# A change to a kernel

A Trainium2 kernel in raw Bass. Each change is traced through the code before it is run; then its result is given, and at the end why.

## The inputs

From the reference program:

~~~python
D_MODEL = 1024
BATCH = 1
SEQ = 2048
DEPTH = 1
DEC_BATCH = 1
DEC_SEQ = 32
PAST_LEN = 128
CHUNK = 64
POOL_WIDTH = D_MODEL // 2
POOL_GROUPS = 4
POOL_GROUP_DIM = POOL_WIDTH // POOL_GROUPS
POOL_WINDOWS = (2, 4, 8, 16)
POOL_HIST = max(POOL_WINDOWS) - 1
GMLP_WIDTH = D_MODEL // 2
GMLP_HEADS = 4
GMLP_HEAD_DIM = GMLP_WIDTH // GMLP_HEADS
GMLP_CHUNK = 128
N_BRANCH = 2
IN_COLS = POOL_WIDTH + 2 * GMLP_WIDTH + N_BRANCH * D_MODEL
N_GROUPS = 4
EXPERTS_PER_GROUP = 4
N_EXPERTS = N_GROUPS * EXPERTS_PER_GROUP
TOP_K = 2
D_EXPERT = D_MODEL // 2
DISPATCH_BLOCK = 256
EPS = 1e-6
kernel_name = "hybrid_pool_gmlp_hmoe_stream_step"
_drawn_inputs = setup_inputs
def setup_inputs(seed: int = 0) -> dict:
    key = jax.random.key(seed)
    ks = jax.random.split(key, 24)
    f32 = jnp.float32
    nrm = lambda k, s, sc: jax.random.normal(k, s, f32) * sc
    return {
        "x_prompt": nrm(ks[0], (BATCH, SEQ, D_MODEL), 1.0),
        "x_sample": nrm(ks[1], (DEC_BATCH, DEC_SEQ, D_MODEL), 1.0),
        "state_pool": nrm(ks[2], (DEPTH, DEC_BATCH, POOL_HIST, POOL_WIDTH), 0.5),
        "g_mix": 1.0 + nrm(ks[3], (DEPTH, D_MODEL), 0.02),
        "w_in": nrm(ks[4], (DEPTH, D_MODEL, IN_COLS), D_MODEL ** -0.5),
        "w_pool": nrm(ks[5], (DEPTH, POOL_GROUPS, POOL_GROUP_DIM, POOL_GROUP_DIM), POOL_GROUP_DIM ** -0.5),
        "pool_scale": 1.0 + nrm(ks[6], (DEPTH, POOL_WIDTH), 0.1),
        "g_v": 1.0 + nrm(ks[7], (DEPTH, GMLP_WIDTH), 0.02),
        "w_spatial": nrm(ks[8], (DEPTH, GMLP_HEADS, GMLP_CHUNK, GMLP_CHUNK), GMLP_CHUNK ** -0.5),
        "b_spatial": 1.0 + nrm(ks[9], (DEPTH, GMLP_HEADS, GMLP_CHUNK), 0.1),
        "w_up_pool": nrm(ks[10], (DEPTH, POOL_WIDTH, D_MODEL), POOL_WIDTH ** -0.5),
        "w_up_gmlp": nrm(ks[11], (DEPTH, GMLP_WIDTH, D_MODEL), GMLP_WIDTH ** -0.5),
        "w_out": nrm(ks[12], (DEPTH, D_MODEL, D_MODEL), D_MODEL ** -0.5),
        "g_ffn": 1.0 + nrm(ks[13], (DEPTH, D_MODEL), 0.02),
        "w_group": nrm(ks[14], (DEPTH, D_MODEL, N_GROUPS), D_MODEL ** -0.5),
        "b_group": nrm(ks[15], (DEPTH, N_GROUPS), 0.01),
        "w_router": nrm(ks[16], (DEPTH, D_MODEL, N_EXPERTS), D_MODEL ** -0.5),
        "b_router": nrm(ks[17], (DEPTH, N_EXPERTS), 0.01),
        "w_gate": nrm(ks[18], (DEPTH, N_EXPERTS, D_MODEL, D_EXPERT), D_MODEL ** -0.5),
        "w_up": nrm(ks[19], (DEPTH, N_EXPERTS, D_MODEL, D_EXPERT), D_MODEL ** -0.5),
        "w_down": nrm(ks[20], (DEPTH, N_EXPERTS, D_EXPERT, D_MODEL), D_EXPERT ** -0.5),
        "g_final": 1.0 + nrm(ks[21], (D_MODEL,), 0.02),
    }
def setup_inputs(seed=0):
    import zlib
    import numpy as np
    out = dict(_drawn_inputs(seed))
    spreads = {}
    factors = {'g_v': 2.829, 'g_ffn': 2.739, 'b_group': 8.0, 'b_router': 6.377, 'g_final': 2.745}
    for name, (base, spread) in spreads.items():
        noise = np.random.default_rng([zlib.crc32(name.encode()), seed]).standard_normal(out[name].shape)
        drawn = base * np.exp(spread * noise) if base else spread * noise
        out[name] = __import__('jax').numpy.asarray(drawn.astype(out[name].dtype))
    for name, factor in factors.items():
        out[name] = (out[name] * factor).astype(out[name].dtype)
    return out
~~~

## The kernel

This version passes the check below. Parts that the changes do not touch are left out, as marked.

~~~python
from contextlib import ExitStack
import concourse.bass as bass
from concourse import mybir
F32 = mybir.dt.float32
F32R = mybir.dt.float32r
BF16 = mybir.dt.bfloat16
I32 = mybir.dt.int32
U32 = mybir.dt.uint32
ALU = mybir.AluOpType
ACT = mybir.ActivationFunctionType
AX = mybir.AxisListType.X
P = 128
D = 1024
KD = D // P
SEQ = 2048
SAMPLE = 32
HALF = 512
# ... lines 18 to 20 left out
GROUP = 512
TPG = GROUP // P
NPROMPT = SEQ // GROUP
NT = SEQ // P + 1
NG, EPG = 4, 4
NE = NG * EPG
BPE = (SEQ + SAMPLE + P - 1) // P
NSLOT = NE * BPE
MINBLK = 2
# ... lines 30 to 35 stand in the diff
SPLITS_ACT = SPLITS - 1
LAST = NPROMPT - 1
WIDE = GROUP + SAMPLE
def products(nc, out, pairs):
    n = len(pairs)
    last = None
    for i, ((lh, ll), (rh, rl)) in enumerate(pairs):
        nc.tensor.matmul(out, lh, rh, start=(i == 0), stop=False)
        nc.tensor.matmul(out, lh, rl, start=False, stop=False)
        last = nc.tensor.matmul(out, ll, rh, start=False, stop=(i == n - 1))
    return last
def tiles_of(g):
# ... lines 48 to 51 left out
    return sum(len(tiles_of(q)) for q in range(g))
# ... lines 53 to 71 left out
def wait_apart(eng, s, value, passed):
    eng.wait_ge(s, value)
    eng.sem_inc(passed, 1)
# ... lines 75 to 79 left out
        self.rows, self.rows2 = tiles_of(g), tiles_of(g + 1)
        self.nt, self.nt2 = len(self.rows), len(self.rows2)
        self.first, self.first2 = tiles_before(g), tiles_before(g + 1)
# ... lines 83 to 99 left out
def build(nc, x_prompt, x_sample, state_pool, g_mix, w_in, w_pool, pool_scale, g_v, w_spatial, b_spatial,
          w_up_pool, w_up_gmlp, w_out, g_ffn, w_group, b_group, w_router, b_router, w_gate, w_up, w_down,
          g_final, y_prompt, y_sample, new_pool_prompt, new_pool_sample, new_v):
    outer = ExitStack()
    def sem(name):
        return outer.enter_context(nc.semaphore(name))
    def tiles(stack):
        def sb(name, shape, dt=F32):
            return stack.enter_context(nc.sbuf_tensor(name, shape, dt))
# ... lines 109 to 115 stand in the diff
        running = keep("running", [P, NE])
        iota16 = keep("iota16", [P, NE])
        blk_tab = keep("blk_tab", [P, 2 * NE], I32)
        gate_in, up_in, gf_in = sem("gate_in"), sem("up_in"), sem("gf_in")
        psum = [outer.enter_context(nc.psum_tensor(f"bank{b}", [P, 512], F32)) for b in range(8)]
        with ExitStack() as early:
            raw_gu = tiles(early)("raw_gate_up", [P, 2 * KD, HALF])
            gf = tiles(early)("gf", [P, D])
# ... lines 124 to 130 stand in the diff
    w_in, w_out = v["w_in"], v["w_out"]
    h_dram, hn_dram, slot_dram = v["h_dram"], v["hn_dram"], v["slot_dram"]
    bankA = [psum[5], psum[6]]
    bankR, bankC = psum[4], psum[7]
    bankV = [*psum[0:4], bankC]
    stack = ExitStack()
    with stack:
        sb = v["tiles"](stack)
# ... lines 139 to 141 left out
            s1 = v["tiles"](shared)
# ... lines 143 to 154 left out
        S = sb("S", [P, 4, WIDE])
        S_flat = S[:, :, :].rearrange("p a n -> p (a n)")
# ... lines 157 to 180 left out
        half_neg = sb("half_neg", [P, 1])
        TM = TPG + 1
        ss = sb("ss", [P, 3 * TM])
        ms = sb("ms", [P, 3 * TM])
        rs = sb("rs", [P, 3 * TM])
        VC, HC = TM, 2 * TM
# ... lines 187 to 189 left out
        inside = sb("inside", [P, TM, NG])
        el = sb("el", [P, TM, NE])
        gidx = sb("gidx", [P, TM])
        mask = sb("mask", [P, 2, TM, NE])
        msum = sb("msum", [P, TM, NE])
        rank = sb("rank", [P, TM, NE])
        pen = sb("pen", [P, TM, NG])
# ... lines 197 to 207 stand in the diff
        high7 = sb("high7", [P, 2, TM], I32)
        const_in, const_tr, const_ok, setup, dve_setup = (sem(s) for s in (
            "const_in", "const_tr", "const_ok", "setup", "dve_setup"))
        gmix_in, gv_in, tri_ok = sem("gmix_in"), sem("gv_in"), sem("tri_ok")
        x_first = [sem(f"x_first{t}") for t in range(TM)]
        passed_pool, passed_dve = sem("passed_pool"), sem("passed_dve")
# ... lines 214 to 273 left out
        def full(eng, ph, *key):
            b, q = ph.use(*key)
            eng.wait_ge(a_full[b], q + 1)
            return b
        def freed(eng, ph, *key):
            b, q = ph.use(*key)
            eng.wait_ge(a_free[b], q + 1)
        def panel_done(eng, ph, i):
# ... lines 282 to 290 left out
            elif i in (14, 16, 18):
                eng.wait_ge(half_used, 3 * ph.g + 2 + (i - 14) // 2)
                return
            elif i in (15, 17):
                eng.wait_ge(o_full, 2 * ph.first + (1 if i == 15 else 2) * ph.nt)
                return
            elif i == 19:
                eng.wait_ge(v_full, ph.first2 + ph.nt2)
                return
            else:
# ... lines 301 to 307 stand in the diff
        def _(sp):
            consts = [
                (wp_raw, v["w_pool"][0].rearrange("g c d -> c g d")),
                (wsp_raw, v["w_spatial"][0].rearrange("h i j -> i h j")),
                (bsp[:, :, :].rearrange("p h i -> p (h i)"),
                 v["b_spatial"].rearrange("a h i -> a (h i)").broadcast_to([P, HALF])),
                (gffn[:, :], v["g_ffn"].broadcast_to([P, D])),
# ... lines 315 to 321 left out
            def early_loads(i):
                if i == 0:
                    for t in range(TPG):
                        sp.dma_start(xb[:, t, :], x_prompt[0, t * P:(t + 1) * P, :]).then_inc(x_first[t], 16)
                        if t == 0:
                            sp.dma_start(gmix[:, :], v["g_mix"].broadcast_to([P, D])).then_inc(gmix_in, 16)
                    load_panel(PhaseOne(-1), 0)
                else:
                    sp.dma_start(xrow(TPG)[0:SAMPLE, :], x_sample[0, :, :]).then_inc(x_first[TPG], 16)
# ... lines 331 to 354 left out
            def body(ph):
# ... lines 356 to 376 left out
                if not ph.next:
                    panel_done(sp, ph, 12)
                    for k0, w, landed in ((0, v["w_gate"], v["gate_in"]), (KD, v["w_up"], v["up_in"])):
                        sp.dma_start(v["raw_gu"][:, k0:k0 + KD, :], w[0, 0].rearrange("(k p) f -> p k f", p=P))\
                            .then_inc(landed, 16)
                    store_h(ph, range(ph.nt))
            passes(body)
            sp.wait_ge(v_out, 16)
            sp.wait_ge(h_out, 16 * NT)
            for s in range(3):
                sp.wait_ge(hn_out[s], 16 * stores_of_hn(NPROMPT, s))
            for c, out in ((0, v["new_pool_prompt"]), (1, v["new_pool_sample"])):
                sp.wait_ge(hist_ok, c + 1)
                sp.dma_start(out[0, 0, :, :], histT[1:16, c, :]).then_inc(hist_out, 16)
            sp.wait_ge(hist_out, 32)
        @block.gpsimd
        def _(pool):
            nc.gpsimd.memset(state, 0.0).then_inc(setup, 1)
            nc.gpsimd.memset(half_neg[:, :], -0.5).then_inc(setup, 1)
# ... lines 396 to 401 stand in the diff
                           allow_small_or_imprecise_dtypes=True).then_inc(setup, 1)
            nc.gpsimd.iota(tok_all[:, :], pattern=[[P, NT]], base=0, channel_multiplier=1).then_inc(setup, 1)
            nc.gpsimd.memset(lg[:, :, 4:8], NEG).then_inc(setup, 1)
            nc.gpsimd.memset(running[:, :], 0.0).then_inc(setup, 1)
            nc.gpsimd.memset(msum[:, :, :], 0.0).then_inc(setup, 1)
            pool.wait_ge(setup, N_SETUP - 2)
            nc.gpsimd.affine_select(out=ident[:, :], in_=ones[:, :], compare_op=ALU.is_equal, fill=0.0, base=0,
                                    pattern=[[-1, P]], channel_multiplier=1).then_inc(setup, 1)
            nc.gpsimd.affine_select(out=upper[:, :], in_=ones[:, :], compare_op=ALU.is_gt, fill=0.0, base=0,
                                    pattern=[[1, P]], channel_multiplier=-1).then_inc(setup, 1)
            pool.dma_start(slot_dram.rearrange("(p n) o -> p n o", p=P), empty).then_inc(scattered, 16)
            for rows in (h_dram, hn_dram):
                pool.dma_start(rows[SEQ + SAMPLE:SEQ + SAMPLE + P, :], zero_rows).then_inc(spare_out, 16)
            def rsqrt(ms_sem, value, rows, col, done):
                pool.wait_ge(ms_sem, value)
                nc.gpsimd.tensor_tensor(rs[0:rows, col:col + 1], ms[0:rows, col:col + 1], half_neg[0:rows, :],
                                        ALU.pow).then_inc(done, 1)
            def scatter(ph):
                pool.wait_ge(dest_ok, ph.g + 1)
                wait_apart(pool, scattered, 16 + 32 * ph.first, passed_pool)
                for t in range(ph.nt):
                    r = ph.rows[t]
                    for c in range(2):
                        nc.gpsimd.indirect_dma_start(
                            out=slot_dram,
                            out_offset=bass.IndirectOffsetOnAxis(ap=dest[0:r, c, t:t + 1], axis=0),
                            in_=pay[0:r, c, t, :], in_offset=None).then_inc(scattered, 16)
            def body(ph):
# ... lines 430 to 440 left out
                if ph.pro:
                    pool.wait_ge(const_in, 16 * N_CONST)
                    nc.gpsimd.affine_select(out=wsp_raw, in_=wsp_raw, compare_op=ALU.is_ge, fill=0.0, base=0,
                                            pattern=[[0, 4], [-1, P]], channel_multiplier=1).then_inc(tri_ok, 1)
# ... lines 445 to 456 left out
        def _(act):
# ... lines 458 to 477 left out
            def squares_of_x(ph, tiles):
                if ph.nt2 and not ph.pro:
                    act.wait_ge(x_in, 16 * (ph.g + 1))
                for t in tiles:
# ... lines 482 to 486 left out
                    nc.scalar.activation(junk[0:r, :], xrow(t)[0:r, :], ACT.Square,
                                         accum_out=ss[0:r, t:t + 1]).then_inc(x_ss, 1)
            def body(ph):
# ... lines 490 to 541 left out
                if not ph.pro:
# ... lines 543 to 547 left out
                    for t in range(ph.nt):
# ... lines 549 to 552 left out
                        nc.scalar.activation(junk[0:r, :], h(t)[0:r, :], ACT.Square,
                                             accum_out=ss[0:r, HC + t:HC + t + 1]).then_inc(h_ss, 1)
# ... lines 555 to 560 left out
                for t in range(max(ph.nt, ph.nt2)):
                    if t < ph.nt2:
                        r = ph.rows2[t]
                        act.wait_ge(v_full, first2 + t + 1)
                        nc.scalar.activation(junk[0:r, 0:HALF], bankV[t][0:r, :], ACT.Square,
                                             accum_out=ss[0:r, VC + t:VC + t + 1]).then_inc(v_ss, 1)
# ... lines 567 to 606 left out
                def pa_high(m):
                    if m == 0 and not ph.pro:
                        act.wait_ge(h_out, 16 * (first + ph.nt))
                    for s, (lo_, hi_) in enumerate(ph.segs2):
                        b = full(act, ph, "pm", m, s)
                        nc.scalar.activation(pa[0][:, m, lo_:hi_], bankA[b][:, 0:hi_ - lo_], ACT.Copy,
                                             scale=pscale[:, m:m + 1]).then_inc(pa_hi, 1)
# ... lines 614 to 628 left out
        def _(dve):
            tt, ts, stt = nc.vector.tensor_tensor, nc.vector.tensor_scalar, nc.vector.scalar_tensor_tensor
            lo = lambda out, x, hi: tt(out, x, hi.bitcast(F32), ALU.subtract)
# ... lines 632 to 659 left out
            def mean(ss_sem, value, rows, col, width, done):
                dve.wait_ge(ss_sem, value)
                ts(ms[0:rows, col:col + 1], ss[0:rows, col:col + 1], 1.0 / width, EPS, ALU.mult, ALU.add)\
                    .then_inc(done, 1)
# ... lines 664 to 673 left out
            def rows_of_x(ph, t):
                r, num = ph.rows2[t], ph.first2 + t
                for c in range(2):
                    b = full(dve, ph, "x", t, c)
                    dve.wait_ge(xT_hi, 2 * num + c + 1)
                    lo(xT[1][:, 4 * c:4 * c + 4, t * P:t * P + r],
                       bankA[b][:, :].rearrange("p (k i) -> p k i", k=4)[:, :, 0:r],
                       xT[0][:, 4 * c:4 * c + 4, t * P:t * P + r]).then_inc(a_free[b], 1)
# ... lines 682 to 804 left out
            def place(ph):
# ... lines 806 to 836 left out
                for r, span in ph.spans():
                    stt(dest_f[0:r, :, span], low7[0:r, :, span], float(NSLOT), high7[0:r, :, span],
                        ALU.mult, ALU.add)
                    nc.vector.reciprocal(parts[0:r, 0, span], parts[0:r, 0, span])
                wait_apart(dve, scattered, 16 + 32 * ph.first, passed_dve)
                dve.drain()
                for r, span in ph.spans():
# ... lines 844 to 851 stand in the diff
                        last = stt(dest[0:r, c, span], rec[0:r, span, c], float(BPE), dest_f[0:r, c, span],
                                   ALU.mult, ALU.add)
                last.then_inc(dest_ok, 1)
            def body(ph):
# ... lines 856 to 860 left out
                else:
                    for i in range(2):
                        split(ph, i + 1)
                        for m in (2 * i, 2 * i + 1):
# ... lines 865 to 872 left out
                            lo(pb[1][:, m, 0:n], t1[:, 0:n], pb[0][:, m, 0:n]).then_inc(pb_ok, 1)
# ... lines 874 to 956 left out
        def _(pe):
# ... lines 958 to 973 left out
            def rows_of_x(ph, t):
                r, num = ph.rows2[t], ph.first2 + t
                pe.wait_ge(x_scaled, num + 1)
                for c in range(2):
                    b = take(ph, "x", t, c)
                    for k in range(4):
                        last = nc.tensor.transpose(bankA[b][:, k * P:k * P + r],
                                                   xrow(t)[0:r, (4 * c + k) * P:(4 * c + k + 1) * P],
                                                   ident[0:r, 0:r])
                    last.then_inc(a_full[b], 1)
# ... lines 984 to 987 left out
            def chunk(ph, i, c, name, m, src, ks, segs):
                wh_, wl_ = start_panel(ph, i)
                cols = slice(c * P, (c + 1) * P)
# ... lines 991 to 995 left out
            def token_major(ph, i, t, src, k0, rows, n_acc):
                wh_, wl_ = start_panel(ph, i)
                view = lambda w: w[:, :, :].rearrange("p (k a) n -> p k (a n)", a=2)
                cols = slice(t * P, t * P + rows)
# ... lines 1000 to 1028 left out
            def count(ph):
# ... lines 1030 to 1041 left out
            def spatial(ph, t):
                r = ph.rows2[t]
                pe.wait_ge(vn_ok, ph.first2 + t + 1)
                for hd in range(4):
                    cols = slice(hd * P, (hd + 1) * P)
# ... lines 1047 to 1132 left out
def phase_three(nc, v):
    sem, psum, ident, running, iota16 = (v[k] for k in ("sem", "psum", "ident", "running", "iota16"))
    blk_tab, hn_dram, slot_dram, h_dram = v["blk_tab"], v["hn_dram"], v["slot_dram"], v["h_dram"]
    raw_gu, gate_in, up_in = v["raw_gu"], v["gate_in"], v["up_in"]
    bankG, bankU, bankY = psum[0], psum[1:3], psum[3:5]
    bankX, bankH = psum[5:7], [psum[7], psum[0]]
    stack = ExitStack()
    with stack:
        sb = v["tiles"](stack)
        sb("place_of_raw_gate_up_and_gf", [P, 2 * KD * HALF + D])
        raw_d = sb("raw_d", [P, KH, D])
        gu = [sb("gu_hi", [P, 2 * KD, HALF], F32R), sb("gu_lo", [P, 2 * KD, HALF], F32R)]
        dn = [sb("dn_hi", [P, KH, D], F32R), sb("dn_lo", [P, KH, D], F32R)]
        x = sb("x_rows", [P, D])
        xT = [sb("ex_hi", [P, KD, P], F32R), sb("ex_lo", [P, KD, P], F32R)]
# ... lines 1148 to 1159 stand in the diff
        sums = [sb("sums0", [P, NE]), sb("sums1", [P, NE])]
        passed_pool = sem("passed_pool3")
# ... lines 1162 to 1168 stand in the diff
        ex_hi, ex_lo = sem("ex_hi"), sem("ex_lo")
        g_done, u1_done, sg_ok, hid_ok = (sem(n) for n in ("g_done", "u1_done", "sg_ok", "hid_ok"))
        gu_done = sem("gu_done")
# ... lines 1172 to 1181 stand in the diff
                if peel:
                    per_block(e, lo, lo, True)
                with eng.Fori(lo + 1 if peel else lo, hi) as j:
                    per_block(e, lo, j)
        with nc.Block() as block:
            @block.sync
            def _(sp):
                def load(e):
                    view = lambda w: w[0, bass.ds(e, 1), :, :].rearrange("a (k p) f -> p (a k) f", p=P)
                    sp.wait_ge(e_lo, SPLITS * e + (KD - SPLITS))
                    sp.dma_start(raw_gu[:, 0:KD, :], view(v["w_gate"])).then_inc(gate_in, 16)
                    sp.wait_ge(e_lo, SPLITS * e + (2 * KD - SPLITS))
                    sp.dma_start(raw_gu[:, KD:2 * KD, :], view(v["w_up"])).then_inc(up_in, 16)
                    sp.wait_ge(e_lo, SPLITS * e)
                    sp.dma_start(raw_d[:, :, :], view(v["w_down"])).then_inc(down_in, 16)
                sp.dma_start(v["gf"][:, :], v["g_final"].rearrange("(a n) -> a n", a=1).broadcast_to([P, D]))\
                    .then_inc(v["gf_in"], 16)
                sp.wait_ge(x_rows_in, 16)
                sp.dma_start(raw_d[:, :, :], v["w_down"][0, 0].rearrange("(k p) f -> p k f", p=P)).then_inc(down_in, 16)
                with sp.Fori(1, NE) as e:
# ... lines 1202 to 1267 stand in the diff
                    act.wait_ge(gate_in, 16 * e + 16)
# ... lines 1269 to 1277 stand in the diff
                            return
                        if k == 0:
                            act.wait_ge(down_in, 16 * e + 16)
# ... lines 1281 to 1287 stand in the diff
                    act.wait_ge(th_done, 2 * j + 1)
                    nc.scalar.activation(hT[0][:, 0:2, :], bankH[0][:, 0:2 * P].rearrange("p (k i) -> p k i", k=2),
                                         ACT.Copy).then_inc(hT_hi, 1)
# ... lines 1291 to 1306 stand in the diff
                copy = nc.vector.tensor_copy
                lo_half = lambda out, a, hi: tt(out, a, hi.bitcast(F32), ALU.subtract)
                for b in bankY:
                    last = nc.vector.memset(b[:, :], 0.0)
                last.then_inc(y_done, 1)
                ts(blk_i[:, :], running[:, :], float(P - 1), None, ALU.add)
# ... lines 1313 to 1327 left out
                copy(blk_tab[:, 0:NE], blk_f[:, :]).then_inc(tab_ok, 1)
                nc.vector.memset(sums[0][:, 0:1], 0.0).then_inc(hT_lo, 1)
                nc.vector.memset(sums[0][:, 1:2], 0.0).then_inc(gu_done, 1)
                def rows_low(count):
                    for c in range(2):
                        dve.wait_ge(ex_hi, count + c)
# ... lines 1334 to 1345 stand in the diff
                def hidden_low(c):
                    lo_half(hT[1][:, 2 * c:2 * c + 2, :], bankH[c][:, 0:2 * P].rearrange("p (k i) -> p k i", k=2),
                            hT[0][:, 2 * c:2 * c + 2, :]).then_inc(hT_lo, 1)
                def per_block(e, lo, j, first=False):
                    def down(k):
# ... lines 1351 to 1356 stand in the diff
                    dve.wait_ge(u1_done, j + 1)
                    tt(hid[:, 0:256], bankU[0][:, 0:256], sg[:, 0:256], ALU.mult).then_inc(hid_ok, 1)
                    down(0)
                    dve.wait_ge(hT_hi, 2 * j + 1)
# ... lines 1361 to 1366 stand in the diff
                        rows_low(2 * j + 3)
                    dve.wait_ge(hT_hi, 2 * j + 2)
                    hidden_low(1)
                    down(3)
# ... lines 1371 to 1376 stand in the diff
                    pe.wait_ge(x_rows_in, count)
                    for c in range(2):
                        for k in range(4):
                            last = nc.tensor.transpose(bankX[c][:, k * P:(k + 1) * P],
                                                       x[:, (4 * c + k) * P:(4 * c + k + 1) * P], ident[:, :])
                    last.then_inc(x_tr, 1)
# ... lines 1383 to 1393 left out
                def per_block(e, lo, j, first=False):
                    early = 5 if first else 0
                    up = lambda c, k: accumulate(bankU[c][:, 0:256], xT, k, gu, KD + k,
                                                 slice(c * 256, (c + 1) * 256), k, KD)
                    pe.wait_ge(ex_lo, 2 * j + 2)
                    pe.wait_ge(hT_lo, 2 * j + 1)
                    for k in range(KD):
                        pe.wait_ge(e_lo, SPLITS * e + k + 1)
                        last = accumulate(bankG[:, :], xT, k, gu, k, slice(0, HALF), k, KD)
                    last.then_inc(g_done, 1)
                    for k in range(KD):
                        pe.wait_ge(e_lo, SPLITS * e + KD + k + 1)
                        last = up(0, k)
                        if k < early:
                            up(1, k)
                    last.then_inc(u1_done, 1)
                    for k in range(early, KD):
                        last = up(1, k)
                        if k == (6 if first else 4):
                            pe.wait_ge(hid_ok, 2 * j + 1)
# ... lines 1414 to 1420 stand in the diff
                        if k == 2:
                            pe.wait_ge(hT_lo, 2 * j + 3)
                        for half in range(2):
                            last = accumulate(bankY[half][:, :], hT, k, dn, k, slice(half * HALF, (half + 1) * HALF),
                                              k, KH)
                        if k == 0:
                            pe.wait_ge(hid_ok, 2 * j + 2)
# ... lines 1428 to 1504 stand in the diff
_OUTS = [(1, SEQ, D), (1, SAMPLE, D), (1, 1, HIST, HALF), (1, 1, HIST, HALF), (1, 1, SAMPLE, HALF)]
def kernel(**inputs):
    import numpy as np
# ... lines 1508 to 1520 left out
~~~

## The check

Each version is built for the chip and then run in the instruction-level simulator with its race detector on. The run must end, and the outputs must be finite and agree with the reference within bounds. A version can fail by a data race, a semaphore race, a deadlock, NaN or inf, wrong values, a read of memory that it has not written, or a refusal by the build. The simulator fills memory that was never written with NaN and refuses most reads of bytes that still belong to an earlier tile.

## Change 1, to the kernel above

~~~diff
--- before.py
+++ after.py
@@ -30,6 +30,8 @@
 MAXBLK = (2 * (SEQ + SAMPLE)) // P + MINBLK * NE
 EPS = 1e-6
 NEG = -3.0e38
+FIELDS = 3
+NOWHERE = 1 << 20
 NPAN = 22
 PRE = 4
 SPLITS = 20
@@ -109,7 +111,7 @@
         return sb
     h_dram = nc.dram_tensor("h_rows", [SEQ + SAMPLE + P, D], F32).ap()
     hn_dram = nc.dram_tensor("hn_rows", [SEQ + SAMPLE + P, D], F32).ap()
-    slot_dram = nc.dram_tensor("slot_table", [P * NSLOT, 2], I32).ap()
+    slot_dram = nc.dram_tensor("slot_table", [P * NSLOT, FIELDS], I32).ap()
     with outer:
         keep = tiles(outer)
         ident = keep("ident", [P, P])
@@ -124,7 +126,6 @@
         shared = dict(locals())
         phase_one(nc, shared)
         phase_three(nc, shared)
-        phase_four(nc, shared)
 def phase_one(nc, v):
     sem, psum, ident, running, iota16 = (v[k] for k in ("sem", "psum", "ident", "running", "iota16"))
     x_prompt, x_sample = v["x_prompt"], v["x_sample"]
@@ -197,11 +198,12 @@
         rec = sb("rec", [P, TM, 2])
         exps = sb("exps", [P, TM, NG + 1])
         parts = sb("parts", [P, 2, TM])
-        pay = sb("pay", [P, 2, TM, 2], I32)
+        pay = sb("pay", [P, 2, TM, FIELDS], I32)
         dest_f = sb("dest_f", [P, 2, TM])
         dest = sb("dest", [P, 2, TM], I32)
         tok_all = sb("tok_all", [P, NT], I32)
-        empty = S_flat[:, D:D + 2 * NSLOT].rearrange("p (n o) -> p n o", o=2).bitcast(I32)
+        sample_all = sb("sample_all", [P, NT], I32)
+        empty = S_flat[:, D:D + FIELDS * NSLOT].rearrange("p (n o) -> p n o", o=FIELDS).bitcast(I32)
         zero_rows = S_flat[:, 0:D]
         histT = xb[0:16, 0:2, 0:HALF]
         low7 = sb("low7", [P, 2, TM], I32)
@@ -301,7 +303,7 @@
                 b, q = ph.use("a", 2 * (i - 20) + 1, len(ph.segs2) - 1)
             eng.wait_ge(a_full[b], q + 1)
         N_CONST = 10
-        N_SETUP = 13
+        N_SETUP = 16
         block_stack = ExitStack()
         block = block_stack.enter_context(nc.Block())
         @block.sync
@@ -396,6 +398,10 @@
             nc.gpsimd.memset(ones[:, :], 1.0).then_inc(setup, 1)
             nc.gpsimd.memset(zero_rows, 0.0).then_inc(setup, 1)
             nc.gpsimd.memset(empty[:, :, 1:2], 0).then_inc(setup, 1)
+            nc.gpsimd.memset(empty[:, :, 2:3], NOWHERE).then_inc(setup, 1)
+            nc.gpsimd.memset(sample_all[:, 0:NT - 1], NOWHERE).then_inc(setup, 1)
+            nc.gpsimd.iota(sample_all[:, NT - 1:NT], pattern=[[0, 1]], base=0, channel_multiplier=1)\
+                .then_inc(setup, 1)
             nc.gpsimd.iota(empty[:, :, 0:1], pattern=[[0, NSLOT], [0, 1]], base=SEQ + SAMPLE, channel_multiplier=1)\
                 .then_inc(setup, 1)
             nc.gpsimd.iota(iota16[:, :], pattern=[[1, NE]], base=0, channel_multiplier=0,
@@ -844,8 +850,9 @@
                     weight = pay[0:r, :, span, 1:2].rearrange("p c t o -> p c (t o)").bitcast(F32)
                     column = ph.token_column(span.start)
                     for c in range(2):
-                        nc.vector.tensor_copy(pay[0:r, c, span, 0:1].rearrange("p t o -> p (t o)"),
-                                              tok_all[0:r, column:column + span.stop - span.start])
+                        for field, table in ((0, tok_all), (2, sample_all)):
+                            nc.vector.tensor_copy(pay[0:r, c, span, field:field + 1].rearrange("p t o -> p (t o)"),
+                                                  table[0:r, column:column + span.stop - span.start])
                     nc.vector.tensor_copy(weight[:, 0, :], parts[0:r, 0, span])
                     tt(weight[:, 1, :], parts[0:r, 0, span], second(r, span), ALU.mult)
                     for c in range(2):
@@ -1148,12 +1155,18 @@
         sg = sb("sg", [P, HALF])
         hid = sb("hid", [P, HALF])
         hT = [sb("hT_hi", [P, KH, P], F32R), sb("hT_lo", [P, KH, P], F32R)]
-        y = sb("y_rows", [P, D])
-        slots = sb("slots", [P, NSLOT, 2], I32)
-        idx = sb("idx", [P, 2], I32)
-        idx_1 = sb("idx_1", [P, 2], I32)
-        idx_2 = sb("idx_2", [P, 2], I32)
-        idx_out = sb("idx_out", [P, 2], I32)
+        h_rows = sb("h_of_block", [P, D])
+        z = sb("z_rows", [P, D])
+        final = sb("final_rows", [P, D])
+        sq = sb("sq_junk", [P, D], BF16)
+        ssz = sb("ssz", [P, 1])
+        msz = sb("msz", [P, 1])
+        rsz = sb("rsz", [P, 1])
+        half_neg = sb("half_neg3", [P, 1])
+        slots = sb("slots", [P, NSLOT, FIELDS], I32)
+        idx = sb("idx", [P, FIELDS], I32)
+        idx_h = sb("idx_h", [P, FIELDS], I32)
+        idx_y = sb("idx_y", [P, FIELDS], I32)
         spare = sb("spare", [P, 2])
         blk_f = sb("blk_f", [P, NE])
         blk_i = sb("blk_i", [P, NE], I32)
@@ -1162,7 +1175,7 @@
         tab_ok = sem("tab_ok")
         down_in = sem("down_in")
         spare_ok = sem("spare_ok")
-        moved = sem("moved")
+        moved_h, moved_y = sem("moved_h"), sem("moved_y")
         e_hi, e_lo = sem("e_hi"), sem("e_lo")
         idx_ok, x_rows_in = sem("idx_ok"), sem("x_rows_in")
         x_tr = sem("x_tr")
@@ -1172,10 +1185,15 @@
         th_done, hT_hi = sem("th_done"), sem("hT_hi")
         hT_lo = sem("hT_lo")
         y_done = sem("y_done")
-        y_read = sem("y_read")
-        y_out = sem("y_out")
-        def experts(eng, per_expert, per_block, peel=False):
-            with eng.Fori(0, NE) as e:
+        slots_in, h_rows_in = sem("slots_in"), sem("h_rows_in")
+        z_ok, z_ss, z_ms, z_rs, final_ok = (sem(n) for n in ("z_ok", "z_ss", "z_ms", "z_rs", "final_ok"))
+        z_out, prompt_out, sample_out = sem("z_out"), sem("prompt_out"), sem("sample_out")
+        def experts(eng, per_expert, per_block, peel=False, skip_first=False):
+            if skip_first:
+                hi = eng.value_load(blk_tab[0:1, NE:NE + 1], min_val=MINBLK, max_val=MAXBLK)
+                with eng.Fori(1, hi) as j:
+                    per_block(0, 0, j)
+            with eng.Fori(1 if skip_first else 0, NE) as e:
                 lo = eng.value_load(blk_tab[0:1, bass.ds(e, 1)], min_val=0, max_val=MAXBLK - 1)
                 hi = eng.value_load(blk_tab[0:1, bass.ds(e + NE, 1)], min_val=1, max_val=MAXBLK)
                 per_expert(e, lo)
@@ -1202,66 +1220,94 @@
                     load(e)
             @block.gpsimd
             def _(pool):
-                pool.dma_start(slots[:, :, :], slot_dram.rearrange("(p n) o -> p n o", p=P)).then_inc(y_out, 16)
+                pool.dma_start(slots[:, :, :], slot_dram.rearrange("(p n) o -> p n o", p=P)).then_inc(slots_in, 16)
                 nc.gpsimd.memset(spare[:, :], 0.0).then_inc(spare_ok, 1)
-                for c in range(2):
-                    nc.gpsimd.memset(y[:, c * HALF:(c + 1) * HALF], 0.0).then_inc(y_read, 1)
-                for tile in (idx, idx_1):
-                    nc.gpsimd.iota(tile[:, 0:1], pattern=[[0, 1]], base=SEQ + SAMPLE, channel_multiplier=1)\
-                        .then_inc(spare_ok, 1)
-                    nc.gpsimd.memset(tile[:, 1:2], 0).then_inc(spare_ok, 1)
-                nc.gpsimd.memset(sg[:, :], 0.0).then_inc(x_tr, 1)
-                pool.wait_ge(spare_ok, 5)
-                pool.wait_ge(y_out, 16)
+                nc.gpsimd.memset(half_neg[:, :], -0.5).then_inc(spare_ok, 1)
+                nc.gpsimd.iota(idx_h[:, 0:1], pattern=[[0, 1]], base=SEQ + SAMPLE, channel_multiplier=1)\
+                    .then_inc(spare_ok, 1)
+                nc.gpsimd.memset(idx_h[:, 1:2], 0).then_inc(spare_ok, 1)
+                nc.gpsimd.memset(idx_h[:, 2:3], NOWHERE).then_inc(spare_ok, 1)
+                nc.gpsimd.memset(sg[:, :], 0.0).then_inc(spare_ok, 1)
+                pool.wait_ge(spare_ok, 6)
+                pool.wait_ge(slots_in, 16)
                 pool.wait_ge(tab_ok, 1)
-                def fetch_and_add(col, j):
-                    wait_apart(pool, x_tr, j + 1, passed_pool)
-                    nc.gpsimd.tensor_copy(idx_2[:, :], idx_1[:, :]).then_inc(moved, 1)
-                    wait_apart(pool, moved, 3 * j + 1, passed_pool)
-                    nc.gpsimd.tensor_copy(idx_1[:, :], idx[:, :]).then_inc(moved, 1)
-                    wait_apart(pool, moved, 3 * j + 2, passed_pool)
-                    if col is not None:
-                        nc.gpsimd.tensor_copy(idx[:, :], slots[:, col, :].rearrange("p n o -> p (n o)"))\
-                            .then_inc(idx_ok, 1)
-                        wait_apart(pool, idx_ok, j + 1, passed_pool)
-                        nc.gpsimd.indirect_dma_start(out=x[:, :], out_offset=None, in_=hn_dram,
-                                                     in_offset=bass.IndirectOffsetOnAxis(ap=idx[:, 0:1], axis=0))\
-                            .then_inc(x_rows_in, 16)
-                    wait_apart(pool, y_out, 16 * j + 16, passed_pool)
-                    nc.gpsimd.tensor_copy(idx_out[:, :], idx_2[:, :]).then_inc(moved, 1)
-                    wait_apart(pool, moved, 3 * j + 3, passed_pool)
-                    wait_apart(pool, y_read, 2 * j + 2, passed_pool)
-                    nc.gpsimd.indirect_dma_start(out=h_dram, in_=y[:, :], in_offset=None, compute_op=ALU.add,
-                                                 out_offset=bass.IndirectOffsetOnAxis(ap=idx_out[:, 0:1], axis=0))\
-                        .then_inc(y_out, 16)
+                def rows_of_h():
+                    nc.gpsimd.indirect_dma_start(out=h_rows[:, :], out_offset=None, in_=h_dram,
+                                                 in_offset=bass.IndirectOffsetOnAxis(ap=idx_h[:, 0:1], axis=0))\
+                        .then_inc(h_rows_in, 16)
+                def rows_of_x(col, j):
+                    nc.gpsimd.tensor_copy(idx[:, :], slots[:, col, :].rearrange("p n o -> p (n o)"))\
+                        .then_inc(idx_ok, 1)
+                    wait_apart(pool, idx_ok, j + 1, passed_pool)
+                    nc.gpsimd.indirect_dma_start(out=x[:, :], out_offset=None, in_=hn_dram,
+                                                 in_offset=bass.IndirectOffsetOnAxis(ap=idx[:, 0:1], axis=0))\
+                        .then_inc(x_rows_in, 16)
+                def store_z(n):
+                    wait_apart(pool, z_ok, 2 * n, passed_pool)
+                    nc.gpsimd.indirect_dma_start(out=h_dram, in_=z[:, :], in_offset=None,
+                                                 out_offset=bass.IndirectOffsetOnAxis(ap=idx_h[:, 0:1], axis=0))\
+                        .then_inc(z_out, 16)
+                def store_final(n):
+                    wait_apart(pool, z_ms, n, passed_pool)
+                    nc.gpsimd.tensor_tensor(rsz[:, :], msz[:, :], half_neg[:, :], ALU.pow).then_inc(z_rs, 1)
+                    wait_apart(pool, final_ok, n, passed_pool)
+                    wait_apart(pool, moved_y, n, passed_pool)
+                    for to, field, last, landed in ((v["y_prompt"], 0, SEQ - 1, prompt_out),
+                                                    (v["y_sample"], 2, SAMPLE - 1, sample_out)):
+                        nc.gpsimd.indirect_dma_start(
+                            out=to[0], in_=final[:, :], in_offset=None, bounds_check=last, oob_is_err=False,
+                            out_offset=bass.IndirectOffsetOnAxis(ap=idx_y[:, field:field + 1], axis=0))\
+                            .then_inc(landed, 16)
+                rows_of_x(slice(0, 1), 0)
+                rows_of_h()
+                nc.gpsimd.tensor_copy(idx_y[:, :], idx_h[:, :]).then_inc(moved_y, 1)
+                def next_h(n):
+                    store_z(n - 1)
+                    wait_apart(pool, z_out, 16 * n - 16, passed_pool)
+                    wait_apart(pool, moved_y, n - 1, passed_pool)
+                    nc.gpsimd.tensor_copy(idx_h[:, :], idx[:, :]).then_inc(moved_h, 1)
+                    wait_apart(pool, moved_h, n - 1, passed_pool)
+                    rows_of_h()
+                def next_final(n):
+                    wait_apart(pool, prompt_out, 16 * n - 16, passed_pool)
+                    wait_apart(pool, sample_out, 16 * n - 16, passed_pool)
+                    nc.gpsimd.tensor_copy(idx_y[:, :], idx_h[:, :]).then_inc(moved_y, 1)
                 def per_block(e, lo, j):
                     col = nc.s_assert_within(pool.snap(e * BPE + j - lo), 0, NSLOT - 1,
                                               skip_runtime_bounds_check_because="an expert has at most BPE blocks")
-                    fetch_and_add(bass.ds(col, 1), j)
-                experts(pool, lambda e, lo: None, per_block)
+                    next_h(j + 1)
+                    store_final(j)
+                    next_final(j + 1)
+                    wait_apart(pool, x_tr, j, passed_pool)
+                    rows_of_x(bass.ds(col, 1), j)
+                experts(pool, lambda e, lo: None, per_block, skip_first=True)
                 total = pool.value_load(blk_tab[0:1, 2 * NE - 1:2 * NE], min_val=1, max_val=MAXBLK)
-                fetch_and_add(slice(0, 1), total)
-                fetch_and_add(None, total + 1)
-                wait_apart(pool, y_out, 16 * total + 48, passed_pool)
+                next_h(total + 1)
+                store_final(total)
+                next_final(total + 1)
+                wait_apart(pool, x_tr, total, passed_pool)
+                rows_of_x(slice(0, 1), total)
+                store_final(total + 1)
+                wait_apart(pool, z_out, 16 * total, passed_pool)
+                wait_apart(pool, x_rows_in, 16 * total + 16, passed_pool)
+                wait_apart(pool, prompt_out, 16 * total + 16, passed_pool)
+                wait_apart(pool, sample_out, 16 * total + 16, passed_pool)
             @block.scalar
             def _(act):
-                act.wait_ge(spare_ok, 5)
+                act.wait_ge(spare_ok, 6)
                 act.wait_ge(tab_ok, 1)
                 def use_sigmoid_table(c):
                     nc.scalar.activation(spare[:, c:c + 1], spare[:, c:c + 1], ACT.Sigmoid)
-                def rows_high(count, j2):
+                def rows_high(count):
                     act.wait_ge(x_tr, count)
                     for c in range(2):
                         nc.scalar.activation(xT[0][:, 4 * c:4 * c + 4, :],
                                              bankX[c][:, :].rearrange("p (k i) -> p k i", k=4), ACT.Copy)\
                             .then_inc(ex_hi, 1)
-                rows_high(2, None)
-                def weigh(j):
-                    act.wait_ge(y_done, j + 1)
-                    act.wait_ge(moved, 3 * j + 6)
-                    for c in range(2):
-                        nc.scalar.activation(y[:, c * HALF:(c + 1) * HALF], bankY[c][:, :], ACT.Copy,
-                                             scale=idx_out[:, 1:2].bitcast(F32)).then_inc(y_read, 1)
+                rows_high(1)
+                def square(n):
+                    act.wait_ge(z_ok, 2 * n)
+                    nc.scalar.activation(sq[:, :], z[:, :], ACT.Square, accum_out=ssz[:, 0:1]).then_inc(z_ss, 1)
                 def split(e, lo):
                     use_sigmoid_table(1)
                     act.wait_ge(gu_done, lo + 1)
@@ -1269,9 +1315,8 @@
                     for k in range(1, 2 * KD):
                         if k == KD:
                             act.wait_ge(up_in, 16 * e + 16)
-                        if k == KD + 6:
-                            weigh(lo)
                         nc.scalar.activation(gu[0][:, k, :], raw_gu[:, k, :], ACT.Copy).then_inc(e_hi, 1)
+                    square(lo + 1)
                 def per_block(e, lo, j, first=False):
                     def down(k):
                         if not first:
@@ -1281,7 +1326,7 @@
                         nc.scalar.activation(dn[0][:, k, :], raw_d[:, k, :], ACT.Copy).then_inc(e_hi, 1)
                     if not first:
                         use_sigmoid_table(0)
-                        weigh(j)
+                        square(j + 1)
                     act.wait_ge(g_done, j + 1)
                     nc.scalar.activation(sg[:, :], bankG[:, :], ACT.Sigmoid).then_inc(sg_ok, 1)
                     down(0)
@@ -1291,16 +1336,16 @@
                     down(1)
                     down(2)
                     if not first:
-                        rows_high(j + 3, j)
+                        rows_high(j + 2)
                     act.wait_ge(th_done, 2 * j + 2)
                     nc.scalar.activation(hT[0][:, 2:4, :], bankH[1][:, 0:2 * P].rearrange("p (k i) -> p k i", k=2),
                                          ACT.Copy).then_inc(hT_hi, 1)
                     down(3)
                     if first:
-                        rows_high(j + 3, j)
+                        rows_high(j + 2)
                 experts(act, split, per_block, peel=True)
                 total = act.value_load(blk_tab[0:1, 2 * NE - 1:2 * NE], min_val=1, max_val=MAXBLK)
-                weigh(total)
+                square(total + 1)
             @block.vector
             def _(dve):
                 tt, ts, stt = nc.vector.tensor_tensor, nc.vector.tensor_scalar, nc.vector.scalar_tensor_tensor
@@ -1334,12 +1379,29 @@
                         lo_half(xT[1][:, 4 * c:4 * c + 4, :], bankX[c][:, :].rearrange("p (k i) -> p k i", k=4),
                                 xT[0][:, 4 * c:4 * c + 4, :]).then_inc(ex_lo, 1)
                 rows_low(1)
+                dve.wait_ge(v["gf_in"], 16)
+                def add(n):
+                    dve.wait_ge(y_done, n)
+                    dve.wait_ge(h_rows_in, 16 * n)
+                    for c in range(2):
+                        cols = slice(c * HALF, (c + 1) * HALF)
+                        stt(z[:, cols], bankY[c][:, :], idx_h[:, 1:2].bitcast(F32), h_rows[:, cols],
+                            ALU.mult, ALU.add).then_inc(z_ok, 1)
+                def mean(n):
+                    dve.wait_ge(z_ss, n)
+                    ts(msz[:, :], ssz[:, :], 1.0 / D, EPS, ALU.mult, ALU.add).then_inc(z_ms, 1)
+                def scale(n):
+                    dve.wait_ge(z_rs, n)
+                    dve.wait_ge(moved_y, n)
+                    stt(final[:, :], z[:, :], rsz[:, 0:1], v["gf"][:, :], ALU.mult, ALU.mult).then_inc(final_ok, 1)
                 def split(e, lo):
                     dve.wait_ge(gate_in, 16 * e + 16)
                     dve.wait_ge(gu_done, lo + 1)
                     copy(gu[0][:, 0, :], raw_gu[:, 0, :])
                     dve.drain()
                     for k in range(2 * KD):
+                        if k == KD + 5:
+                            add(lo + 1)
                         if k:
                             dve.wait_ge(e_hi, SPLITS_ACT * e + k)
                         lo_half(gu[1][:, k, :], raw_gu[:, k, :], gu[0][:, k, :]).then_inc(e_lo, 1)
@@ -1351,6 +1413,9 @@
                         if first:
                             dve.wait_ge(e_hi, SPLITS_ACT * e + 2 * KD + k)
                             lo_half(dn[1][:, k, :], raw_d[:, k, :], dn[0][:, k, :]).then_inc(e_lo, 1)
+                    if not first:
+                        add(j + 1)
+                    mean(j + 1)
                     dve.wait_ge(sg_ok, j + 1)
                     tt(sg[:, :], bankG[:, :], sg[:, :], ALU.mult)
                     dve.drain()
@@ -1361,6 +1426,7 @@
                     hidden_low(0)
                     dve.wait_ge(gu_done, j + 2)
                     tt(hid[:, 256:512], bankU[1][:, 0:256], sg[:, 256:512], ALU.mult).then_inc(hid_ok, 1)
+                    scale(j + 1)
                     down(1)
                     down(2)
                     if not first:
@@ -1371,6 +1437,10 @@
                     if first:
                         rows_low(2 * j + 3)
                 experts(dve, split, per_block, peel=True)
+                total = dve.value_load(blk_tab[0:1, 2 * NE - 1:2 * NE], min_val=1, max_val=MAXBLK)
+                add(total + 1)
+                mean(total + 1)
+                scale(total + 1)
             @block.tensor
             def _(pe):
                 def rows_of_x(count):
@@ -1414,7 +1484,7 @@
                             hidden_transposed(0)
                     last.then_inc(gu_done, 1)
                     rows_of_x(16 * j + 32)
-                    pe.wait_ge(y_read, 2 * j + 4)
+                    pe.wait_ge(z_ok, 2 * j + 2)
                     pe.wait_ge(hT_lo, 2 * j + 2)
                     for k in range(KH):
                         pe.wait_ge(e_lo, SPLITS * e + 2 * KD + k + 1)
@@ -1428,77 +1498,6 @@
                             hidden_transposed(1)
                     last.then_inc(y_done, 1)
                 experts(pe, lambda e, lo: None, per_block, peel=True)
-def phase_four(nc, v):
-    sem, h_dram, gf, gf_in = v["sem"], v["h_dram"], v["gf"], v["gf_in"]
-    GROUPS = [(i * TPG * P, P, TPG) for i in range(NPROMPT)] + [(SEQ, SAMPLE, 1)]
-    LAST = NPROMPT
-    stack = ExitStack()
-    with stack:
-        sb = v["tiles"](stack)
-        sb("place_of_gf", [P, 2 * KD * HALF + D])
-        rows = [sb(f"final{i}", [P, tiles, D]) for i, (_, _, tiles) in enumerate(GROUPS)]
-        out = sb("out", [P, NT, D])
-        sq = sb("sq", [P, 2, D], BF16)
-        ss = sb("ss4", [P, NT])
-        ms = sb("ms4", [P, NT])
-        rs = sb("rs4", [P, NT])
-        half_neg = sb("half_neg4", [P, 1])
-        ss_ok, ms_ok, root_ok, out_ok, half_ok = (
-            sem(n) for n in ("ss_ok", "ms_ok", "root_ok", "out_ok", "half_ok"))
-        h_in = [sem(f"h_in{i}") for i in range((NT + 1) // 2)]
-        stored = sem("stored")
-        tiles_of = [(i, first, r, t) for i, (first, r, tiles) in enumerate(GROUPS) for t in range(tiles)]
-        def rows_view(a, first, r, tiles):
-            return a[first:first + tiles * r, :].rearrange("(t p) d -> p t d", p=r)
-        with nc.Block() as block:
-            @block.sync
-            def _(sp):
-                for i, (first, r, tiles) in enumerate(GROUPS):
-                    for t0 in range(0, tiles, 2):
-                        n = min(2, tiles - t0)
-                        sp.dma_start(rows[i][0:r, t0:t0 + n, :], rows_view(h_dram, first + t0 * r, r, n))\
-                            .then_inc(h_in[(i * TPG + t0) // 2], 16)
-            @block.gpsimd
-            def _(pool):
-                nc.gpsimd.memset(half_neg[:, :], -0.5).then_inc(half_ok, 1)
-                pool.wait_ge(half_ok, 1)
-                for n, (i, first, r, t) in enumerate(tiles_of):
-                    pool.wait_ge(ms_ok, n + 1)
-                    nc.gpsimd.tensor_tensor(rs[0:r, n:n + 1], ms[0:r, n:n + 1], half_neg[0:r, :], ALU.pow)\
-                        .then_inc(root_ok, 1)
-            def store(act, n):
-                i, first, r, t = tiles_of[n]
-                act.wait_ge(out_ok, n + 1)
-                to = v["y_prompt"][0, first + t * P:first + (t + 1) * P, :] if i < LAST else v["y_sample"][0, :, :]
-                act.dma_start(to, out[0:r, n, :]).then_inc(stored, 16)
-            @block.scalar
-            def _(act):
-                for n, (i, first, r, t) in enumerate(tiles_of):
-                    act.wait_ge(h_in[n // 2], 16)
-                    if n >= 2:
-                        act.wait_ge(ss_ok, n - 1)
-                    nc.scalar.activation(sq[0:r, n % 2, :], rows[i][0:r, t, :], ACT.Square,
-                                         accum_out=ss[0:r, n:n + 1]).then_inc(ss_ok, 1)
-                    if n >= 2:
-                        store(act, n - 2)
-                store(act, NT - 2)
-                store(act, NT - 1)
-                act.wait_ge(stored, 16 * NT)
-            @block.vector
-            def _(dve):
-                def scale(n):
-                    i, first, r, t = tiles_of[n]
-                    dve.wait_ge(root_ok, n + 1)
-                    nc.vector.scalar_tensor_tensor(out[0:r, n, :], rows[i][0:r, t, :], rs[0:r, n:n + 1],
-                                                   gf[0:r, :], ALU.mult, ALU.mult).then_inc(out_ok, 1)
-                dve.wait_ge(gf_in, 16)
-                for n, (i, first, r, t) in enumerate(tiles_of):
-                    dve.wait_ge(ss_ok, n + 1)
-                    nc.vector.tensor_scalar(ms[0:r, n:n + 1], ss[0:r, n:n + 1], 1.0 / D, EPS, ALU.mult, ALU.add)\
-                        .then_inc(ms_ok, 1)
-                    if n:
-                        scale(n - 1)
-                scale(NT - 1)
 _INS = ["x_prompt", "x_sample", "state_pool", "g_mix", "w_in", "w_pool", "pool_scale", "g_v", "w_spatial",
         "b_spatial", "w_up_pool", "w_up_gmlp", "w_out", "g_ffn", "w_group", "b_group", "w_router", "b_router",
         "w_gate", "w_up", "w_down", "g_final"]
~~~

### Trace

1. Inventory.
- Constants: `FIELDS = 3` and `NOWHERE = 1 << 20`. `slot_dram` gets 3 columns. `phase_four` goes, both call and body.
- Phase one: `pay` and `empty` widen to 3 fields, `sample_all` is new, `N_SETUP` goes 13 to 16. Three Pool setup instructions and the field-2 copies are new.
- Phase three tiles: `y`, `idx_1`, `idx_2`, `idx_out` go. `h_rows`, `z`, `final`, `sq`, `ssz`, `msz`, `rsz`, `half_neg`, `idx_h`, `idx_y` arrive.
- Semaphores: `moved`, `y_read`, `y_out` go; twelve arrive. `experts` gains `skip_first`.
- Pool: gather h, store z, store final. ACT: `square` for `weigh`, and `rows_high` counts fall by one. DVE: `add`, `mean`, `scale`. PE: `z_ok` for `y_read`.

2. Setup count. Pool increments before its wait are state, half_neg, ones, zero_rows, empty field 1, empty field 2, two for sample_all, the empty iota, iota16, tok_all, lg, running, msum: 14. `pool.wait_ge(setup, N_SETUP - 2)` asks 14, and the two affine selects make 16. The DVE's wait on `setup` is left out; it must cover `sample_all`, which sits ahead of `tok_all`, already needed by the same code.

3. Does `empty` fit? BPE = 2207 // 128 = 17, so NSLOT = 272 and 3 * 272 = 816. The view ends at 1024 + 816 = 1840, and S_flat has 4 * 544 = 2176. The view now reaches into S's fourth row, from 1632. Whether S's first writer waits for `scattered` before touching that row, and where `state` lies, is in omitted lines. No printed line conflicts.

4. Payload contents. Prompt columns of `sample_all` hold 2^20; column 16 holds p. Field 0 of a sample token is 2048 + p. With `bounds_check` 2047 and 31, a prompt token goes only to `y_prompt`, a sample token only to `y_sample`, a padding row (2080 + p, 2^20) to neither. 2^20 is exact in fp32, so the DVE copy keeps it. Both sides of the scatter have 3 fields.

5. Space in phase three, per partition: place 36864, raw_d 16384, gu 65536, dn 32768, x 4096, xT 8192, sg and hid 4096, hT 4096, h/z/final 12288, sq 2048, slots 3264. That is 189632, plus under about 2 KiB of small tiles. The Trainium skill's SBUF page gives about 208 KiB usable, 212992, so more than 20 KiB remain.

6. Numbering. `y_done` starts at 1 from the bankY memset, and block b raises it to b + 2. So `add(n)` takes the product of block n - 2, and n = 1 is a dummy. `idx_h` then holds rows 2080 + p, weight 0, NOWHERE. `spare_ok` increments are spare, half_neg, iota, two memsets, sg: 6, matching both waits. z is 0 * 0 + the zeroed spare rows, msz = EPS, the root is finite, final is 0, and nothing reaches an output.

7. First trips. Pool issues x gather 0, h gather 1, moved_y = 1. DVE split(0): at k = 13, `add(1)` needs y_done 1 and h_rows_in 16; z_ok = 2. Could it wait on ACT in a circle? ACT finishes all its k copies before `square(1)`, so DVE's e_hi waits are met. `mean(1)` takes z_ss 1. `scale(1)` needs z_rs 1: Pool's per_block(1) does store_z(1) (z_ok 2), waits z_out 16, copies idx to idx_h, gathers h, then waits z_ms 1. All come earlier.
PE raises gu_done to 2 before `rows_of_x(32)`, so `scale(1)` after `gu_done, j + 2` does not depend on the x gather that Pool issues after final_ok 1. The circle stays open.

8. Middle trip j = 5. DVE: add(6) needs y_done 6 from block 4 and h_rows_in 96 from Pool's next_h(6) in per_block(5), which needs z_ok 10 from add(5). mean(6), and scale(6) with z_rs 6 from per_block(6) and moved_y 6 from next_final(6) in per_block(5). PE wants x_rows_in 112, the x of block 6, issued after x_tr 6, which is block 5's transpose. ACT's rows_high(7) waits x_tr 7: first call 1, block 5 gives 7. Counts agree. At an expert boundary add moves into split at k = 13; the previous block's PE work needs no DVE item behind it.

9. Overwrites.
- z: add(n+1) waits h_rows_in 16(n+1), issued after z_out 16n; square(n) is covered by the z_ss wait in mean(n); scale(n) is covered by the `y_done` n + 1 wait in add(n+1), which PE raises after its wait for `hT_lo` 2n + 1, incremented by the DVE after scale(n).
- h_rows: the next gather follows z_ok 2n.
- idx_h: overwritten after z_out, z_ok and `moved_y, n - 1`.
- idx: the gather's offset read is closed by x_tr, the copy by moved_h.
- final and idx_y: moved_y n comes after prompt_out and sample_out 16(n-1).
- ssz: square(n+1) waits z_ok 2n+2, behind mean(n). msz and rsz: z_rs n and final_ok n.
- bankY: PE's `z_ok, 2 * j + 2` puts block j's writes after add(j+1)'s reads, so bank 3 or 4 is never touched by both at once.

10. DRAM. The DMA page warns that two DMAs are not ordered by queue. Each z store lands (`z_out, 16 * n - 16`) before the next h gather, and each gather is consumed before the next store. So a token's second expert adds onto the first's result. Is the last output the right one? A token appears in two blocks; the earlier one's output lands before the later one's starts, via next_final's waits, and the later one holds the complete sum. Field-0 indices inside one block are distinct, padding included, and field 2 repeats only `NOWHERE`, which is out of bounds and goes nowhere, so the scatter rule on repeated indices is kept. Phase one's h stores are finished by `sp.wait_ge(h_out, 16 * NT)`.

11. Tail, with T blocks. next_h(T+1) stores z(T), gathers block T-1's rows. store_final(T), next_final(T+1), x_tr T, and a dummy x gather gives x_rows_in 16T + 16, exactly PE's last wait. DVE's add(T+1) uses y_done T + 1. store_final(T+1) writes the last block; z(T+1) need not return to DRAM. Final waits 16T, 16T + 16 three times match the issue counts: T stores of z, T + 1 of each other.

12. Pool's skipped block. `skip_first` runs j from 1 to hi of expert 0, then experts 1 to 15; `rows_of_x(slice(0, 1), 0)` covers block 0 by hand. MINBLK = 2 suits the value_load minimum, though the table's making is partly left out. Column e * BPE + j - lo is unchanged.

13. Operand rules. `stt` takes one PSUM tensor, one SBUF tensor and an SBUF scalar: at most one PSUM tensor input, as the PSUM page asks. Pool touches only SBUF. gf is waited for through gf_in 16 and lies under the placeholder tile. The old sg memset only supplied an x_tr increment; both x_tr users were shifted. Omitted PE lines could hold another wait, but none is visible.

14. Weighing. No fault is met. The riskiest access is the h read-modify-write across blocks, closed by `wait_apart(pool, z_out, 16 * n - 16, passed_pool)`. What remains open is the wider `empty` over S and how all-out-of-bounds scatters are treated. The forecast is a pass.

Verdict before the run: it passes the check (chance of passing: 82 in 100).

### Result

The version passed the check. It also gave the right result on a Trainium2 chip.

## Why change 1 passed

A near version failed with a data race:

~~~text
RaceCondition: Single-core race (core 0)
WRITE(idx_h) without proper synchronization with prior op READ(idx_h) which is Pool instruction #124, but this WRITE is only synchronized with Pool instructions through #121.
Prior Instruction I-10891 :  PL TensorCopy out=[dt.int32@idx_y_set:[[3, 128], [1, 3]]] in=[dt.int32@idx_h_set:[[3, 128], [1, 3]]]  update:S[moved_y]++1
Current Instruction I-10921 :  PL TensorCopy out=[dt.int32@idx_h_set:[[3, 128], [1, 3]]] in=[dt.int32@idx_set:[[3, 128], [1, 3]]]  update:S[moved_h]++1
~~~

From that version to this one:

~~~diff
--- before.py
+++ after.py
@@ -1265,4 +1265,5 @@
                     store_z(n - 1)
                     wait_apart(pool, z_out, 16 * n - 16, passed_pool)
+                    wait_apart(pool, moved_y, n - 1, passed_pool)
                     nc.gpsimd.tensor_copy(idx_h[:, :], idx[:, :]).then_inc(moved_h, 1)
                     wait_apart(pool, moved_h, n - 1, passed_pool)
~~~

The new Pool code keeps three index tiles, and `idx_h` is the easiest to break. `next_final(n-1)` (for n = 2, the copy before the loop) copies it to `idx_y`, then `next_h(n)` overwrites it from `idx`. Its DMA reads are closed: `store_z(n - 1)` is followed by the wait for z_out 16n - 16, and `z_ok` 2n - 2 comes after the DVE waited for the h gather and read the weight. At n = 2 neither covers the copy to `idx_y`. The DVE waits for `moved_y` only in `scale`, and `add(1)` comes before `scale(1)`, so at n = 2 `z_ok` 2 carries no `moved_y`, one short.

The added `wait_apart(pool, moved_y, n - 1, passed_pool)` supplies it. The near version lacks only that line, and its message names the pair: `idx_y` copied from `idx_h` with `moved_y`++, then `idx_h` written from `idx` with `moved_h`++, synchronized only through #121 while the read is #124. Which trip it was is likely the first, n = 2. The rule, that Pool program order does not count as completion, comes from the message.

The GPSIMD page describes stale reads across different cores. Both copies cover 128 partitions, so each core meets its own rows in order; harm on a chip is unlikely, not run.

The trace in hindsight. The forecast was right. Step 9 decided it for the index tiles: it names `moved_y, n - 1` among the closers of `idx_h`, which is the line the near version lacks. Step 14 instead ranks the h read-modify-write and its `z_out` wait as the riskiest access; that wait is sound, but no shown run tests its removal. Recounted, 14 and 16 setup increments, 1840 of 2176, 189632 bytes, `x_rows_in` 112, and T and T + 1 transfers all hold. Steps 2 and 3 rested on left-out lines (the DVE's wait on `setup`, the first writer of S), and step 13 on left-out PE lines. The result settles these for this version, along with the out-of-bounds scatters left open in step 14; the correct chip run supports that too.

To carry over. When a Pool tile is both copied out and overwritten by Pool instructions in a rotated loop, find the wait or an explicit drain that proves the copy complete before the overwrite, and check the first trip, where the copy stands before the loop, on its own.
